# A change to a kernel

A Trainium2 kernel in Tile. Each change is traced through the code before it is run; then its result is given, and at the end why.

## The inputs

From the reference program:

~~~python
D_MODEL = 2048
BATCH = 1
SEQ = 256
DEPTH = 1
CHUNK = 64
N_META = 16
Q_BLOCK = 128
EPS = 1e-6
D_SSM = D_MODEL // 2
SSM_GROUP = 16
N_SSM_GROUPS = D_SSM // SSM_GROUP
SSM_STATE = 64
DT_MIN = 1e-3
DT_MAX = 1e-1
MLA_HEADS = 8
QK_NOPE = 128
QK_ROPE = 64
V_HEAD = 128
Q_LORA = 512
KV_LORA = 256
D_ATTN = MLA_HEADS * V_HEAD
ROPE_BASE = 10000.0
D_MIX = D_SSM + D_ATTN
D_IN = D_SSM + Q_LORA + KV_LORA + QK_ROPE
D_FF = 5504
CONV_W = 3
_first_inputs = first_inputs
_narrow_inputs = first_inputs
DEPTH_2 = 2
HEAD_DIM = 128
N_MIXERS = 4
HEADS_PER_MIXER = D_MODEL // HEAD_DIM // N_MIXERS
GROUP_WIDTH = HEADS_PER_MIXER * HEAD_DIM
MIX_WIDTH = N_MIXERS * GROUP_WIDTH
ROPE_THETA = 500000.0
ROPE_FRACTION = 4
NSA_KV_WIDTH = HEAD_DIM
NSA_CMP_BLOCK = 32
NSA_CMP_STRIDE = 16
NSA_CMP_HIDDEN = 256
NSA_SLC_BLOCK = 64
NSA_TOPK = 16
NSA_LOCAL_BLOCKS = 2
NSA_WINDOW = 512
DIFF_QK_DIM = HEAD_DIM // 2
D_FF_2 = 5632
CONV_WIDTH = 3
NEG_INF = -1e30
FORCE_SCORE = 1e9
def setup_inputs(seed=0):
    out = dict(first_inputs(seed))
    for name, value in second_inputs(seed + 1).items():
        if name != "x":
            out[name + "_2"] = value
    return out
def setup_inputs(seed=0):
    import zlib
    import numpy as np
    out = dict(_drawn_inputs(seed))
    spreads = {}
    factors = {'lam_re': 3.229,
     'norm_mix_pre_2': 8.0,
     'norm_mix_post_2': 8.0,
     'norm_mlp_pre_2': 8.0,
     'norm_mlp_post_2': 8.0,
     'nsa_pe_k_2': 8.0,
     'nsa_pe_v_2': 8.0,
     'nsa_cmp_k1_2': 8.0,
     'nsa_cmp_k2_2': 8.0,
     'nsa_cmp_v1_2': 8.0,
     'nsa_cmp_v2_2': 7.11,
     'fox_forget_bias_2': 8.0,
     'diff_lambda_2': 8.0,
     'diff_norm_2': 64.0,
     'mlp_conv_b_2': 28.234}
    for name, (base, spread) in spreads.items():
        noise = np.random.default_rng([zlib.crc32(name.encode()), seed]).standard_normal(out[name].shape)
        drawn = base * np.exp(spread * noise) if base else spread * noise
        out[name] = jnp.asarray(drawn.astype(out[name].dtype))
    for name, factor in factors.items():
        out[name] = (out[name] * factor).astype(out[name].dtype)
    return out
~~~

## The kernel

This version passes the check below. Parts that the changes do not touch are left out, as marked.

~~~python
import math
from collections import deque
from contextlib import ExitStack
import numpy as np
import concourse.bass as bass
import concourse.tile as tile
from concourse import mybir
import concourse._compat as _compat
def _quiet(msg, *args, **kwargs):
    kwargs.pop("level", None)
_compat.warn_once_per_call_stack = _quiet
_compat.log.warn_once_per_call_stack = _quiet
# ... lines 13 to 15 left out
OP = mybir.AluOpType
# ... lines 17 to 19 left out
NEG = -1e30
D = 2048
L = 272
LQ = 258
S = 256
CB = 16
NP1 = 43
NP2 = 44
# ... lines 28 to 64 left out
    return np.ascontiguousarray(np.stack(out), dtype=np.float32)
# ... lines 66 to 70 left out
A_SEQ = [0, 3, 1, 2]
# ... lines 72 to 102 left out
    return np.ascontiguousarray(np.stack(out), dtype=np.float32)
# ... lines 104 to 110 left out
def _consts1():
# ... lines 112 to 127 left out
    mm = np.full((128, 128), NEG, f)
# ... lines 129 to 131 left out
    return np.ascontiguousarray(np.concatenate([C, Sn, R.T, mA, mB, mm, iota], 1), dtype=f)
C1 = dict(cos=(0, 272), sin=(272, 544), R=(544, 672), mask=(672, 1088), mm=(1088, 1216), iota=(1216, 1488))
def _consts2():
# ... lines 135 to 137 left out
    parts = []
# ... lines 139 to 143 left out
    for t in range(2):
        nk = 128 * (t + 1)
        kk = nk - 1 - np.arange(nk)
# ... lines 147 to 178 left out
    at, off = {}, 0
    for n, a in parts:
        at[n] = (off, off + a.shape[1])
        off += a.shape[1]
    return np.ascontiguousarray(np.concatenate([a for _, a in parts], 1), dtype=f), at
_C2, C2 = _consts2()
def layout(i):
# ... lines 186 to 197 left out
    cw = np.concatenate([i["conv_w"][0], i["conv_b"]], 0)
# ... lines 199 to 214 left out
    for l in range(2):
        g2.append(np.concatenate([_cols(i[n][l]) for n in (
            "norm_mix_pre_2", "norm_mix_post_2", "norm_mlp_pre_2", "norm_mlp_post_2", "diff_norm_2")], 1))
# ... lines 218 to 222 left out
        cw = np.concatenate([i["mlp_conv_w_2"][l], i["mlp_conv_b_2"][l][None]], 0)
# ... lines 224 to 232 left out
class _Model:
    def __init__(self):
        self.wr, self.rd, self.alias = {}, {}, {}
    def keys(self, ap):
# ... lines 237 to 239 left out
        lo = ap.offset % pitch if pitch > 1 else ap.offset
        hi = lo
# ... lines 242 to 247 left out
    def run(self, clk, eng, outs, ins, cost, done=60.0):
# ... lines 249 to 268 left out
        self.model, self.pool, self.name, self.bufs, self.n = model, pool, name, bufs, {}
    def tile(self, shape, dt, name, bufs=None):
        t = self.pool.tile(shape, dt, name=name, **({} if bufs is None else dict(bufs=bufs)))
        c = self.n.get(name, 0)
        self.n[name] = c + 1
        self.model.alias[t.name] = (self.name, name, c % (bufs or self.bufs))
        return t
class _Engine:
    def __init__(self, k, eng, name):
        self.k, self.eng, self.name = k, eng, name
        self.clk = 0.0
        self.set = None
    def cost(self, name, out, ins, kw, a):
# ... lines 282 to 292 left out
        c += 93.0 * sum(not isinstance(kw.get(x, 0.0), (int, float)) for x in ("scale", "bias", "accum_out"))
# ... lines 294 to 298 left out
    def __getattr__(self, name):
        f = getattr(self.eng, name)
        def call(out, *a, **kw):
# ... lines 302 to 304 left out
            if name == "tensor_tensor_reduce":
                outs.append(ins.pop())
# ... lines 307 to 309 left out
class _Side:
    def __init__(self, gen):
        self.gen, self.ready, self.done = gen, 0.0, False
class Kern:
    NRAW = 5
    NQ = 8
    def __init__(self, ctx, tc, A, out, parts, taps):
        self.ctx, self.tc, self.nc, self.A, self.out, self.taps = ctx, tc, tc.nc, A, out, taps or {}
        nc = self.nc
        self.t = 0.0
        self.sides = []
        self.model = _Model()
        self.V = _Engine(self, nc.vector, "V")
        self.G = _Engine(self, nc.gpsimd, "G")
# ... lines 324 to 329 stand in the diff
        per = A["w2"].shape[0] // 2
        for l in range(2):
            if "l%d" % l in parts:
                for u in range(per):
                    units.append((A["w2"][l * per + u], 1088 if 8 <= u < 12 else 2048))
        self.units = units
        self.nl = self.ns = self.np = 0
        self.raws, self.ready = {}, deque()
        p = self.keep = self.pool("keep")
        self.X = p.tile([128, 16, L], F32, name="X")
        self.xp = self.pool("xp")
        self.xh, self.xl = [None] * 16, [None] * 16
        self.ident = p.tile([128, 128], F32, name="ident")
        self.ones = p.tile([128, 2], F32, name="ones")
        self.mhalf = p.tile([128, 4], F32, name="mhalf")
        self.wraw = self.pool("wraw", self.NRAW)
        self.wh = self.pool("wh", self.NQ)
        self.wl = self.pool("wl", self.NQ)
        self.work = self.pool("work", 2)
# ... lines 349 to 351 left out
        self.B = [self.P2[b // 2][:, b % 2] for b in range(8)]
    def pool(self, name, bufs=1, st=None, **kw):
        return _Pool(self.model, (st or self.ctx).enter_context(self.tc.tile_pool(name=name, bufs=bufs, reuse_waits="tile", **kw)), name, bufs)
    def slot(self, name, c, dt=F32R):
        pool = self.xp if name[0] == "x" else self.yp
        return pool.tile([128, L], dt, name="%s%d" % (name, c))
    def newx(self, c):
        self.xh[c], self.xl[c] = self.slot("xh", c), self.slot("xl", c)
        return self.xh[c], self.xl[c]
# ... lines 361 to 379 left out
    def side(self, gen):
        s = _Side(gen)
        self.sides.append(s)
        return s
    def run_until(self, cond):
        while not cond():
            self.pump()
            if not cond():
                self.t += 100
    def after(self, *engines, extra=150):
        return max([e.clk for e in engines]) + extra - self.t
    def mm(self, out, lhsT, rhs, start=True, stop=True, n=None, **kw):
        n = n or out.shape[-1]
        c = max(107.0, n / 2.4) * (4 if lhsT.dtype == F32 else 1)
        if "tile_position" in kw:
            c /= 4
        self.t = self.model.run(self.t, "P", [out], [lhsT, rhs], c)
        self.nc.tensor.matmul(out, lhsT, rhs, start=start, stop=stop, skip_group_check=True, **kw)
# ... lines 398 to 401 left out
    def load_ahead(self, upto):
        while self.nl < min(upto, 2 * len(self.units)):
# ... lines 404 to 406 left out
            r = self.wraw.tile([128, 1024], F32, name="wr")
            self.nc.sync.dma_start(r[:, :F], ap[:, j * F:(j + 1) * F])
            self.dclk = self.model.run(self.dclk, "D", [r[:, :F]], [], 1.43 * F, 1900.0)
            self.raws[self.nl] = (r, F)
            self.nl += 1
    def split(self):
        u, j = divmod(self.ns, 2)
        if u >= 2 * len(self.units):
            return False
        self.load_ahead(u + self.NRAW)
        r, F = self.raws[u]
        f = F // 2
        h = self.wh.tile([128, 512], F32R, name="wh")
        l = self.wl.tile([128, 512], F32R, name="wl")
        src = r[:, j * f:(j + 1) * f]
        self.H.activation(h[:, :f], src, AF.Copy)
        self.V.tensor_tensor(l[:, :f], src, h[:, :f].bitcast(F32), OP.subtract)
        self.ready.append((h, l))
        self.ns += 1
        if j == 1:
# ... lines 427 to 436 stand in the diff
        self.t = self.model.run(self.t, "P", [acc], [wh, wl, xh, xl], 3 * max(109.0, n / 2.4))
        nc.tensor.matmul(acc, wh, xh, start=start, stop=False, skip_group_check=True)
        nc.tensor.matmul(acc, wl, xh, start=False, stop=False, skip_group_check=True)
        nc.tensor.matmul(acc, wh, xl, start=False, stop=stop, skip_group_check=True)
    def acc4(self, b, n):
        if n > 256:
            return [self.B[b + a][:, :n] for a in range(4)]
# ... lines 444 to 449 stand in the diff
            h, l = self.next()
            xh, xl = xs(k)
            for a in range(4):
                c = slice(a * 128, a * 128 + 128)
                self.mm3(acc[a], h[:, c], l[:, c], xh, xl,
# ... lines 455 to 473 stand in the diff
            h, l = self.next()
            for t in range(2):
                ts = slice(t * 128, t * 128 + 128)
                self.mm3(acc[t], xh[k][:, ts], xl[k][:, ts], h[:, :f], l[:, :f], k == 0, k == 15)
            self.pump()
        return acc
    def split_act(self, hi, lo, src, gain):
        if gain is None:
            self.H.activation(hi, src, AF.Copy)
            self.V.tensor_tensor(lo, src, hi.bitcast(F32), OP.subtract)
        else:
            self.H.activation(hi, src, AF.Copy, scale=gain)
            self.V.scalar_tensor_tensor(lo, src, gain, hi.bitcast(F32), OP.mult, OP.subtract)
    def square(self, acc, src, first, eng=None):
        if first:
# ... lines 489 to 510 stand in the diff
    def now(self, gen):
        s = _Side(gen)
        while not s.done:
            self._step(s)
            if not s.done and not callable(s.ready):
                self.t = max(self.t, s.ready)
    def start(self):
        nc = self.nc
        nc.vector.memset(self.ones, 1.0)
        nc.vector.memset(self.mhalf, -0.5)
    def block1(self):
        nc, A = self.nc, self.A
        V, G, H = self.V, self.G, self.H
# ... lines 524 to 526 left out
        for c in range(4):
            (nc.sync if c % 2 == 0 else nc.scalar).dma_start(self.X[:, 4 * c:4 * c + 4], hT[:, 4 * c:4 * c + 4])
# ... lines 529 to 532 left out
        gn = dict(mix=g[:, 0:16], ffn=g[:, 16:32], fin=g[:, 32:48], qa=g[:, 48:52], kva=g[:, 52:54],
# ... lines 534 to 547 left out
        Xf = self.X.rearrange("p c n -> p (c n)")
        vv = Xf[:, 0:3072].rearrange("p (t n) -> p t n", t=3)
        qpe = Xf[:, 3072:3072 + 4 * LQ].rearrange("p (a n) -> p a n", a=4)
        kn, qn = [None] * 8, [None] * 8
        kpe = sp.tile([128, L], F32, name="kpe")
        rB = sp.tile([128, L], F32, name="rB1")
        acc0 = self.work.tile([128, L], F32, name="acc")
        def chunk(c):
            xc = self.X[:, c]
            self.split_act(*self.newx(c), xc, gn["mix"][:, c:c + 1])
            self.square(acc0, xc, c == 0)
        state = dict(u=0, s5=0, c=0)
        def pre(i):
            while state["c"] < min(16, 2 * i + 4):
                chunk(state["c"])
                state["c"] += 1
        xs272 = lambda k, a: (self.xh[k], self.xl[k])
        xs258 = lambda k, a: (self.xh[k][:, 14:L], self.xl[k][:, 14:L])
        tg = [0]
        def banks():
            tg[0] ^= 1
            return [self.B[2 * tg[0]], self.B[2 * tg[0] + 1]]
        s5 = self.side(self.s5(sp, sp2, s5p, cc, u, ysm, gn, state))
        two = lambda ap: ap.rearrange("p (j r) -> p r j", r=2)
# ... lines 572 to 578 stand in the diff
        for t in range(0, 8, 2):
            acc = [b[:, :L] for b in banks()]
            self.pair(acc, 16, xs272, pre if t == 0 else None)
            if t == 0:
                ev["first"] = self.side(first_evac(acc))
            else:
                if t == 2:
                    self.run_until(lambda: ev["first"].done)
                for a in range(2):
                    V.tensor_tensor(two_(u[t + a]), two(acc[a]), two(rB), OP.mult)
                state["u"] = t + 2
        accq = self.work.tile([128, L], F32, name="acc")
        qa_ = [(self.slot("yh", 8 + c), self.slot("yl", 8 + c)) for c in range(4)]
        qah = lambda c: (qa_[c][0][:, :LQ], qa_[c][1][:, :LQ])
        for t in range(0, 4, 2):
            acc = [b[:, :LQ] for b in banks()]
            self.pair(acc, 16, xs258)
            for a in range(2):
                raw = self.work.tile([128, L], F32, name="ra")[:, :LQ]
                V.tensor_tensor(raw, acc[a], rB[:, 14:L], OP.mult)
                self.square(accq[:, :LQ], raw, t + a == 0)
                self.split_act(*qah(t + a), raw, gn["qa"][:, t + a:t + a + 1])
# ... lines 601 to 607 stand in the diff
        acc = [b[:, :L] for b in banks()]
        self.pair(acc, 16, xs272)
        for a in range(2):
            raw = self.work.tile([128, L], F32, name="ra")
# ... lines 612 to 618 stand in the diff
            for kk in range(4):
                k = 4 * i + kk
                c = slice(kk * 128, kk * 128 + 128)
                self.mm3(acc, h[:, c], l[:, c], self.xh[k], self.xl[k], k == 0, k == 15)
            self.pump()
        V.tensor_tensor(kpe, acc, rB, OP.mult)
        def rope(dst, n, c0):
            yield self.after(V)
            bank = self.B[7][:, :n]
            self.mm(bank, cc["R"], dst)
            a = self.work.tile([128, L], F32, name="ra")[:, :n]
            V.tensor_tensor(a, bank, cc["sin"][:, c0:c0 + n], OP.mult)
            G.tensor_tensor(dst, dst, cc["cos"][:, c0:c0 + n], OP.mult)
            V.tensor_tensor(dst, dst, a, OP.add)
        ropes = [self.side(rope(kpe, L, 0))]
        xq = lambda k, a: qah(k)
        for t in range(0, 12, 2):
            acc = [b[:, :LQ] for b in banks()]
            self.pair(acc, 4, xq)
            if t == 0:
                self.run_until(lambda: sq_.done)
            for a in range(2):
                if t < 8:
                    qn[t + a] = self.slot("xl", 8 + t + a, F32)
                dst = qn[t + a][:, :LQ] if t < 8 else qpe[:, t - 8 + a]
                V.tensor_tensor(dst, acc[a], rqB[:, :LQ], OP.mult)
                if t >= 8:
                    ropes.append(self.side(rope(dst, LQ, 14)))
        xk = lambda k, a: kvh(k)
        for t in range(0, 8, 2):
            acc = [b[:, :L] for b in banks()]
            self.pair(acc, 2, xk)
            if t == 0:
                self.run_until(lambda: sk_.done)
            for a in range(2):
                kn[t + a] = self.slot("xh", 8 + t + a, F32)
                V.tensor_tensor(kn[t + a], acc[a], rkB, OP.mult)
        wid = (128, 128, 16)
        for hf in range(2):
            accs = [self.B[b] for b in ((0, 1, 2) if hf == 0 else (3, 0, 1))]
            for k in range(2):
                h, l = self.next()
                kh, kl = kvh(k)
                for t in range(3):
                    ts = slice(128 * t, 128 * t + wid[t])
                    self.mm3(accs[t][:wid[t], :], kh[:, ts], kl[:, ts], h, l, k == 0, k == 1)
                self.pump()
            for t in range(3):
                w = wid[t]
                H.activation(vv[:w, t, hf * 512:hf * 512 + 512], accs[t][:w, :], AF.Copy, scale=rkt[:w, t:t + 1])
        self.run_until(lambda: all(r.done for r in ropes))
# ... lines 670 to 676 stand in the diff
        xo = lambda base: (lambda k, a: (yh[base + k][:, :LQ], yl[base + k][:, :LQ]))
        for t in range(0, 16, 2):
            acc = [b[:, :LQ] for b in banks()]
            self.pair(acc, 8, xo(8))
            if t == 0:
                self.run_until(lambda: sb_.done)
            for a in range(2):
                tmp = self.work.tile([128, L], F32, name="ra")[:, :LQ]
                xc = self.X[:, t + a, 14:L]
                V.tensor_tensor(tmp, acc[a], rbB[:, :LQ], OP.mult)
                G.tensor_tensor(xc, xc, tmp, OP.add)
        self.run_until(lambda: s5.done)
        acca = self.work.tile([128, L], F32, name="acc")[:, :LQ]
        def gsplit(c):
            a, b = self.newx(c)
            H.activation(ysm[c], ysm[c], AF.Gelu_apprx_tanh)
            self.split_act(a[:, :LQ], b[:, :LQ], ysm[c][:, 14:L], None)
        state["c"] = 0
        def gpre(i):
            while state["c"] < min(8, i + 3):
                gsplit(state["c"])
                state["c"] += 1
        for gq in range(2):
            acc = self.s4(4 * gq, range(8), lambda k: (self.xh[k][:, :LQ], self.xl[k][:, :LQ]), LQ, gpre if gq == 0 else None)
            for a in range(4):
                j = 4 * gq + a
                sg = self.work.tile([128, L], F32, name="ra")[:, :LQ]
                H.activation(sg, acc[a], AF.Sigmoid, bias=gn["bglu"][:, j:j + 1])
                ya = self.work.tile([128, L], F32, name="ra")[:, :LQ]
                V.tensor_tensor(ya, sg, ysm[j][:, 14:L], OP.mult)
                yh[j] = self.slot("yl", 4) if j == 0 else self.slot("yh", j - 1)
                yl[j] = self.slot("yh", 7) if j == 0 else self.slot("yl", j - 1 if j < 5 else j)
# ... lines 709 to 715 stand in the diff
            self.pair(acc, 8, xo(0))
            if t == 0:
                self.run_until(lambda: sa_.done)
            for a in range(2):
                c = t + a
                tmp = self.work.tile([128, L], F32, name="ra")[:, :LQ]
                xc = self.X[:, c, 14:L]
                V.tensor_tensor(tmp, acc[a], raB[:, :LQ], OP.mult)
                V.tensor_tensor(xc, xc, tmp, OP.add)
                self.square(accf, xc, c == 0)
                a_, b_ = self.newx(c)
                self.split_act(a_[:, :LQ], b_[:, :LQ], xc, gn["ffn"][:, c:c + 1])
        mx.close()
        ff = ExitStack()
        fp = self.pool("f1", 1, ff)
        fp2 = self.pool("f1b", 2, ff)
        hh = fp.tile([128, NP1, S], F32, name="hh")
# ... lines 733 to 739 stand in the diff
            acc = [b[0][:, :LQ], b[1][:, :S]]
            self.pair(acc, 16, xf)
            if j == 0:
                self.run_until(lambda: sf_.done)
            gt = fp2.tile([128, LQ], F32, name="gt")
            V.tensor_tensor(gt, acc[0], rfB[:, :LQ], OP.mult)
            vt = fp2.tile([128, S], F32, name="vt")
            V.tensor_tensor(vt, acc[1], rfB[:, 2:LQ], OP.mult)
            cv = self.conv(fp2, gt, cw[:, j], "cv")
# ... lines 749 to 763 stand in the diff
        ff.close()
        return upd
    def conv(self, pool, u, w, name):
        V = self.V
        n = u.shape[-1] - 2
        cv = pool.tile([128, S], F32, name=name)
        V.tensor_scalar(cv, u[:, 2:2 + n], w[:, 2:3], w[:, 3:4], OP.mult, OP.add)
        V.scalar_tensor_tensor(cv, u[:, 1:1 + n], w[:, 1:2], cv, OP.mult, OP.add)
        V.scalar_tensor_tensor(cv, u[:, 0:n], w[:, 0:1], cv, OP.mult, OP.add)
        return cv
    def hsplit(self, pool, hh, k):
        a = pool.tile([128, S], F32R, name="hhh", bufs=5)
# ... lines 776 to 783 stand in the diff
            xh, xl = q.popleft()
            for j in range(4):
                h, l = self.next()
                for a in range(4):
                    c = slice(a * 128, a * 128 + 128)
                    self.mm3(acc[4 * j + a], h[:, c], l[:, c], xh, xl, k == 0 and a % 2 == 0, False)
                self.pump()
        self.dacc, self.dq = acc, q
# ... lines 792 to 808 stand in the diff
        prm = sp.tile([128, 16, 32], F32, name="s5prm")
        P = [prm[:, a] for a in range(16)]
        lre, lim, ldt = s5p[:, 0:32], s5p[:, 32:64], s5p[:, 64:96]
        dt, r, th, n, sn, cs, t0, t1, fre, fim, fr, r2, gre, gim, lr, li = P
        e = self.small.tile([128, 2], F32, name="e")
        V.memset(e, math.e)
        eb = e[:, 0:1].to_broadcast([128, 32])
        G.tensor_tensor(dt, eb, ldt, OP.pow)
        V.tensor_tensor(t0, lre, dt, OP.mult)
        V.tensor_tensor(th, lim, dt, OP.mult)
        G.tensor_tensor(r, eb, t0, OP.pow)
# ... lines 820 to 822 left out
        V.tensor_scalar(n, n, M, None, OP.subtract)
# ... lines 824 to 831 left out
        H.activation(t0, fr, AF.Sin, scale=0.5 * sc)
        H.activation(sn, fr, AF.Sin, scale=sc)
# ... lines 834 to 861 left out
        def weights():
            b4 = lambda ap: ap.rearrange("p (j c) -> p j c", j=4)
            for ct in range(8):
# ... lines 865 to 890 left out
                bank = self.B[7]
# ... lines 892 to 921 left out
        ps = self.P2[2]
# ... lines 923 to 940 left out
        for s in range(16):
# ... lines 942 to 983 left out
            if b == 1:
                yield self.after(G)
                BT, C, m = wts[ct]
                bank = self.B[6]
                self.mm(bank[:, 0:J], m, u[ct][:, 0:J], True, False)
                for o, wi, n_ in ((0, 2, J - 1), (J, 0, J)):
                    for ri in range(2):
                        for j in range(4):
                            rows = slice(32 * j, 32 * j + 32)
                            src = h4[j % 2][ri][:, J * (j // 2):J * (j // 2) + n_]
# ... lines 994 to 1001 left out
    def mla(self, sp, cc, qn, qpe, kn, kpe, vv, yh, yl, accb, gain):
        V, G, H, nc = self.V, self.G, self.H, self.nc
        scale = 1.0 / math.sqrt(192.0)
# ... lines 1005 to 1026 left out
        bank = self.B[0]
        self.mm(bank[:16, 0:128], qm, k8, True, False)
        self.mm(bank[:16, 0:128], zq, km, False, True)
        V.tensor_tensor_reduce(z, bank[:16, 0:128], cc["mm"][:16], -scale, BIG, OP.add, OP.min, s[:, 0:1])
        H.activation(z, z, AF.Exp, bias=s[:, 0:1], scale=-1.0, accum_out=s[:, 1:2])
# ... lines 1032 to 1036 left out
        def head(h, ln):
# ... lines 1038 to 1054 left out
            yield self.after(V)
# ... lines 1056 to 1061 left out
            H.activation(pt0[:, 2:258], b[:, 0:256], AF.Copy)
            V.tensor_copy(pt1[:, 128:256], b[:, 256:384])
            V.tensor_copy(pt1[:16, 0:128], a[:16, 0:128])
            H.activation(pt2[:16], a[:16, 128:256], AF.Copy)
            yield self.after(V, H)
            hs = slice(128 * h, 128 * h + 128)
            O = a[:, 0:LQ]
            self.mm(O, vv[:, 0, hs], pt0, True, False)
            self.mm(O[:, 2:258], vv[:, 1, hs], pt1, False, False)
            self.mm(O[:, 130:258], vv[:16, 2, hs], pt2[:16], False, True)
            yh[8 + h], yl[8 + h] = self.slot("yh", 8 + h), self.slot("yl", 8 + h)
            self.split_act(yh[8 + h][:, :LQ], yl[8 + h][:, :LQ], O, gain[:, h:h + 1])
            self.square(accb, O, h == 0)
            yield 300
        def lanes(i):
            for h in range(i, 8, 2):
                yield from head(h, lane[i])
        ss = [self.side(lanes(0)), self.side(lanes(1))]
        self.run_until(lambda: all(s.done for s in ss))
    def layer(self, l, upd, last):
        nc, A = self.nc, self.A
        V, G, H = self.V, self.G, self.H
        g = self.g2[l]
# ... lines 1085 to 1110 stand in the diff
        yl = yp.tile([128, 12, S], F32R, name="yl2")
        def ys(k, a=0):
            if 8 <= k < 12:
                return self.xl[k - 8][:, :S], self.xl[k - 4][:, :S]
            k = k if k < 8 else k - 4
            return yh[:, k], yl[:, k]
        c2t = yp.tile([128, A["c2"].shape[1]], F32, name="c2t")
# ... lines 1118 to 1121 left out
        G.memset(self.tb, 0.0)
        G.memset(self.pc, 0.0)
        at = ExitStack()
        sp = self.pool("a1_", 1, at)
        sp2 = self.pool("a2_", 2, at)
        lp = self.pool("a4_", 4, at)
        self.lp, self.sp, self.sp2 = lp, sp, sp2
        a2 = sp.tile([128, 836], F32, name="a2t")
        nc.gpsimd.dma_start(a2, A["a2"][l])
# ... lines 1131 to 1137 stand in the diff
        sides = {}
        q = sp2.tile([128, 4, S], F32, name="q")
        qr = sp2.tile([128, 4, S], F32, name="k")
# ... lines 1141 to 1147 stand in the diff
        f_ = self.side(first(accs))
        accs = self.s4(bk(), range(16), xs, S)
        self.run_until(lambda: f_.done)
        for a in range(4):
            V.tensor_tensor(aux[:, a], accs[a], rB, OP.mult)
        sides["cmp"] = self.side(self.compress(E, aux))
        sides["rk"] = self.side(self.rope(aux[:, 2:4], aux[:, 2:4], 2, "A"))
        vsw = sp2.tile([128, 2, 512], F32, name="v")
        accs = self.m2(bk(), self.xh, self.xl, 272)
        for t in range(2):
            H.activation(vsw[:, t, :272], accs[t], AF.Copy, scale=rt[:, t:t + 1])
        self.gates(E, vsw)
        sides["A"] = [self.side(s) for s in self.mix_a(E, q, qr, aux, vsw, sides)]
        def proj(scale):
# ... lines 1162 to 1164 left out
            for dst, sc in ((q, scale), (k, None)):
                accs = self.s4(bk(), range(16), xs, S)
                for a in range(4):
                    if sc is None:
                        V.tensor_tensor(dst[:, a], accs[a], rB, OP.mult)
                    else:
                        V.scalar_tensor_tensor(dst[:, a], accs[a], sc, rB, OP.mult, OP.mult)
                yield dst
            accs = self.m2(bk(), self.xh, self.xl, 512)
            H.activation(v[:, 0], accs[0], AF.Copy, scale=rt[:, 0:1])
            V.tensor_scalar(v[:, 1], accs[1], rt[:, 1:2], None, OP.mult)
            yield v
        it = proj(None)
        dq = next(it)
        rq = self.side(self.rope(dq, dq, 4, "D"))
        dk = next(it)
        rk = self.side(self.rope(dk, dk, 4, "D"))
        dv = next(it)
        ok = lambda: rq.done and rk.done
        sides["D"] = [self.side(s) for s in self.mix_d(E, dq, dk, dv, ok)]
        self.run_until(lambda: all(s.done for s in sides["A"]))
        it = proj(128.0 ** -0.5)
        bq, bkk, bv = next(it), next(it), next(it)
        sides["B"] = [self.side(s) for s in self.mix_b(E, bq, bkk, bv)]
        self.run_until(lambda: all(s.done for s in sides["D"]))
        it = proj(128.0 ** -0.5)
        cq, ck, cv = next(it), next(it), next(it)
        sides["C"] = [self.side(s) for s in self.mix_c(E, cq, ck, cv)]
        b0, b1 = 0, 2
        for i, m in enumerate(A_SEQ):
            self.run_until(lambda: all(s.done for s in sides["ADBC"[i]]))
            for b in (b0, b1):
                a01 = self.s4(b, range(4 * m, 4 * m + 4), ys, S, None, i == 0, i == 3)
        for c in range(16):
# ... lines 1199 to 1234 stand in the diff
        ff = ExitStack()
        fp = self.pool("f2", 1, ff)
        fp2 = self.pool("f2b", 2, ff)
        hh = fp.tile([128, NP2, S], F32, name="hh2")
        cw = fp.tile([128, 2 * NP2, 4], F32, name="cw2")
        nc.gpsimd.dma_start(cw, A["cw2"][l].rearrange("p (a b) -> p a b", b=4))
        rfB = fp.tile([128, S], F32, name="rfB2")
# ... lines 1242 to 1280 stand in the diff
        V, G = self.V, self.G
        c2 = self.c2
        bc = lambda ap: ap[:, None, :].to_broadcast([128, 2, S])
        yield self.after(V)
        for i in range(0, n, 2):
            b = yield from self.take(1)
            ps = self.B[b[0]]
            self.mm(ps, c2("R" + kind), src[:, i:i + 2])
            t = self.sp.tile([128, 2, S], F32, name="rt")
            V.tensor_tensor(t, ps.rearrange("p (a n) -> p a n", a=2), bc(c2("sin" + kind)), OP.mult)
            G.tensor_tensor(dst[:, i:i + 2], src[:, i:i + 2], bc(c2("cos" + kind)), OP.mult)
# ... lines 1292 to 1295 left out
    def take(self, n):
        while len(self.free) < n:
# ... lines 1298 to 1300 left out
    def gates(self, E, vsw):
        V, H = self.V, self.H
        sp = self.sp
        gt = sp.tile([128, 2, 12], F32, name="gt2")
        H.activation(gt, vsw[:, :, 256:268], AF.Exp, scale=-1.0)
# ... lines 1306 to 1312 left out
        H.activation(a, a, AF.Exp, scale=-1.0)
        H.activation(a, a, AF.Ln, bias=1.0)
        V.scalar_tensor_tensor(x, x, 0.0, a, OP.min, OP.subtract)
        E["logf"] = x
    def compress(self, E, aux):
        V, G, H, nc = self.V, self.G, self.H, self.nc
# ... lines 1319 to 1321 left out
        for w in range(2):
            pe = a2[:, 260 + 32 * w:292 + 32 * w]
            src = aux[:, w]
# ... lines 1325 to 1353 left out
        ps = self.B[b[0]]
# ... lines 1355 to 1369 left out
    def probs(self, bank, q, k, z, sm, scale, mul=None, bias=None):
        V, H = self.V, self.H
# ... lines 1372 to 1388 left out
        V = self.V
        V.tensor_scalar(z[:, 0:128], z[:, 0:128], sm[:, 4:5], None, OP.mult)
        V.tensor_scalar(z[:, 128:384], z[:, 128:384], sm[:, 5:6], None, OP.mult)
    def turn(self, bank, z, pt, mask=None):
# ... lines 1393 to 1401 left out
    def mix_a(self, E, q, qr, aux, vsw, sides):
        V, G, H = self.V, self.G, self.H
        sp, c2 = self.sp, self.c2
        scale = 128.0 ** -0.5
        gates = E["gates"]
        done = {}
# ... lines 1408 to 1462 left out
    def mix_c(self, E, q, k, v):
        V, H = self.V, self.H
        ready = {}
# ... lines 1466 to 1499 left out
        V, H = self.V, self.H
# ... lines 1501 to 1528 left out
    def mix_d(self, E, q, k, v, ok):
        V, G, H = self.V, self.G, self.H
        sp = self.sp
        scale = 64.0 ** -0.5
# ... lines 1533 to 1586 left out
    def block2(self, parts, upd):
        nc, A = self.nc, self.A
        self.g2 = []
        for l in range(2):
            self.g2.append(self.keep.tile([128, 65], F32, name="g2_%d" % l))
            nc.gpsimd.dma_start(self.g2[l], A["g2"][l])
        for l in range(2):
            if "l%d" % l in parts:
                upd = self.layer(l, upd, l == 1 or "l1" not in parts)
# ... lines 1596 to 1600 left out
def build(tc, A, out, parts=("b1", "l0", "l1"), taps=None, x_in=None):
    nc = tc.nc
    with ExitStack() as ctx:
# ... lines 1604 to 1606 left out
        if "b1" in parts:
            upd = k.block1()
        else:
            nc.gpsimd.dma_start(k.ident, A["ident"])
            nc.gpsimd.dma_start(k.X[:, :, CB:L], x_in.rearrange("p (c n) -> p c n", c=16))
            upd = None
# ... lines 1613 to 1627 left out
~~~

## The check

Each version is built for the chip and then run in the instruction-level simulator with its race detector on. The run must end, and the outputs must be finite and agree with the reference within bounds. A version can fail by a data race, a semaphore race, a deadlock, NaN or inf, wrong values, a read of memory that it has not written, or a refusal by the build. The simulator fills memory that was never written with NaN and refuses most reads of bytes that still belong to an earlier tile. Tile gives a tile its slot at its first write; tiles of one tag take their slots in the order in which the code first writes them, while other ready work may be reordered; a deadlock over slots is found when the kernel is built.

## Change 1, to the kernel above

~~~diff
--- before.py
+++ after.py
@@ -324,6 +324,8 @@
         self.H = _Engine(self, nc.scalar, "H")
         self.dclk = 0.0
         self.free = [4, 5, 6, 7]
+        self.order = [2, 3, 0, 1]
+        self.lead = self.NQ - 1
         units = []
         if "b1" in parts:
             units += [(A["w1"][u], 2048) for u in range(A["w1"].shape[0])]
@@ -427,10 +429,34 @@
             del self.raws[u]
         return True
     def next(self):
-        while self.ns < self.np + self.NQ - 1 and self.split():
-            pass
+        n = 0
+        while self.ns < self.np + self.lead and self.split():
+            n += 1
+            if n == 2 and self.ns > self.np:
+                break
         self.np += 1
         return self.ready.popleft()
+    def several(self, n):
+        while self.ns < self.np + n:
+            self.split()
+        self.np += n
+        return [self.ready.popleft() for _ in range(n)]
+    def fill(self, n):
+        while n and self.ns < self.np + self.NQ and self.split():
+            n -= 1
+    def staged(self, n, *stages):
+        for i in range(n + len(stages) - 1):
+            for s in reversed(range(len(stages))):
+                if 0 <= i - s < n:
+                    stages[s](i - s)
+            yield i
+    def lead_in(self, gen, ahead):
+        n = [0]
+        def pre(i):
+            self.lead = max(2, self.NQ - 1 - i)
+            while n[0] < i + ahead and next(gen, None) is not None:
+                n[0] += 1
+        return pre
     def mm3(self, acc, wh, wl, xh, xl, start, stop):
         nc = self.nc
         n = acc.shape[-1]
@@ -444,6 +470,8 @@
         return [self.B[b + a // 2][:, (a % 2) * 256:(a % 2) * 256 + n] for a in range(4)]
     def s4(self, b, ks, xs, n, pre=None, start=True, stop=True):
         acc = self.acc4(b, n)
+        if not pre:
+            self.lead = self.NQ - 1
         for i, k in enumerate(ks):
             if pre:
                 pre(i)
@@ -455,19 +483,28 @@
                          start and i == 0 and (n > 256 or a % 2 == 0), stop and i == len(ks) - 1)
             self.pump()
         return acc
-    def pair(self, accs, nk, xs, pre=None, same_bank=False):
-        for i in range(nk // 2):
+    def pair(self, accs, nk, xs, pre=None, same_bank=False, tail=0, evac=None):
+        def part(w, i, a):
+            h, l = w
+            for kk in range(2):
+                k = 2 * i + kk
+                o = kk * 256 + a * 128
+                xh, xl = xs(k, a)
+                self.mm3(accs[a], h[:, o:o + 128], l[:, o:o + 128], xh, xl,
+                         k == 0 and not (same_bank and a), k == nk - 1)
+        for i in range(nk // 2 - tail):
             if pre:
                 pre(i)
-            h, l = self.next()
-            for kk in range(2):
-                k = 2 * i + kk
-                for a in range(2):
-                    o = kk * 256 + a * 128
-                    xh, xl = xs(k, a)
-                    self.mm3(accs[a], h[:, o:o + 128], l[:, o:o + 128], xh, xl,
-                             k == 0 and not (same_bank and a), k == nk - 1)
+            w = self.next()
+            for a in range(2):
+                part(w, i, a)
             self.pump()
+        if tail:
+            ws = self.several(tail)
+            for a in range(2):
+                for i in range(tail):
+                    part(ws[i], nk // 2 - tail + i, a)
+                evac(a)
     def m2(self, b, xh, xl, f, pre=None):
         acc = [self.B[b + t][:, :f] for t in range(2)]
         for k in range(16):
@@ -489,22 +526,41 @@
             self.H.activation(acc, src, AF.Square)
         else:
             n = acc.shape[-1]
-            sq = self.work.tile([128, L], F32, name="sq")
+            sq = self.work.tile([128, L], F32, name="sq", bufs=3)
             self.H.activation(sq[:, :n], src, AF.Square)
             (eng or self.G).tensor_tensor(acc, acc, sq[:, :n], OP.add)
-    def stats(self, acc, n, nfeat, bank, rB, r_tok=None):
+    def sumsq(self, count, n, eng):
+        acc = self.work.tile([128, L], F32, name="acc")[:, :n]
+        parts, t = [acc], {}
+        def sq(c, src):
+            t[c] = acc if c == 0 else self.work.tile([128, L], F32, name="sq", bufs=3)[:, :n]
+            self.H.activation(t[c], src, AF.Square)
+        def add(c):
+            if c == count - 1:
+                parts.append(t[c])
+            elif c > 0:
+                eng.tensor_tensor(acc, acc, t[c], OP.add)
+        return parts, sq, add
+    def turnaround(self, gen):
+        next(gen)
+        self.fill(4)
+        self.now(gen)
+    def stats(self, accs, n, nfeat, bank, rB, r_tok=None, wait=()):
+        if wait:
+            yield self.after(*wait)
         nt = -(-n // 128)
         r = r_tok if r_tok is not None else self.small.tile([128, 4], F32, name="rtok")
         ms = self.small.tile([128, 4], F32, name="ms")
         w = [min(128, n - 128 * t) for t in range(nt)]
         for t in range(nt):
-            self.mm(bank[:w[t], t:t + 1], acc[:, 128 * t:128 * t + w[t]], self.ones[:, 0:1])
+            for i, acc in enumerate(accs):
+                self.mm(bank[:w[t], t:t + 1], acc[:, 128 * t:128 * t + w[t]], self.ones[:, 0:1], i == 0, i == len(accs) - 1)
         full = sum(x == 128 for x in w)
         spans = [(128, 0, full)] + ([(w[-1], full, full + 1)] if full < nt else [])
         for p, a, b in spans:
             self.V.tensor_scalar(ms[:p, a:b], bank[:p, a:b], 1.0 / nfeat, EPS, OP.mult, OP.add)
             self.G.tensor_tensor(r[:p, a:b], ms[:p, a:b], self.mhalf[:p, a:b], OP.pow)
-        yield 1900
+        yield self.after(self.G)
         for t in range(nt):
             self.tr(bank[:, 64 + 128 * t:64 + 128 * t + w[t]], r[:w[t], t:t + 1].to_broadcast([w[t], 128]))
         self.H.activation(rB[:, :n], bank[:, 64:64 + n], AF.Copy)
@@ -572,7 +628,7 @@
         two_ = lambda ap: ap.rearrange("p (r j) -> p r j", r=2)
         ev = {}
         def first_evac(acc):
-            yield from self.stats(acc0, L, D, self.B[7], rB)
+            yield from self.stats([acc0], L, D, self.B[7], rB, wait=(V, G))
             for a in range(2):
                 V.tensor_tensor(two_(u[a]), two(acc[a]), two(rB), OP.mult)
             state["u"] = 2
@@ -601,7 +657,7 @@
         rqB = sp.tile([128, L], F32, name="rqB")
         rkB = sp.tile([128, L], F32, name="rkB")
         rkt = sp.tile([128, 4], F32, name="rkt")
-        sq_ = self.side(self.stats(accq[:, :LQ], LQ, 512, self.B[7], rqB))
+        sq_ = self.side(self.stats([accq[:, :LQ]], LQ, 512, self.B[7], rqB, wait=(V, G)))
         acck = self.work.tile([128, L], F32, name="acc")
         kv_ = [(self.slot("yh", 12 + c), self.slot("yl", 12 + c)) for c in range(2)]
         kvh = lambda c: kv_[c]
@@ -612,7 +668,7 @@
             V.tensor_tensor(raw, acc[a], rB, OP.mult)
             self.square(acck, raw, a == 0)
             self.split_act(*kvh(a), raw, gn["kva"][:, a:a + 1])
-        sk_ = self.side(self.stats(acck, L, 256, self.B[7], rkB, rkt))
+        sk_ = self.side(self.stats([acck], L, 256, self.B[7], rkB, rkt, wait=(V, G)))
         acc = banks()[0][:, :L]
         for i in range(4):
             h, l = self.next()
@@ -670,7 +726,7 @@
         accb = self.work.tile([128, L], F32, name="acc")[:, :LQ]
         self.mla(sp, cc, qn, qpe, kn, kpe, vv, yh, yl, accb, gn["oattn"])
         rbB = sp.tile([128, L], F32, name="rbB")
-        sb_ = self.side(self.stats(accb, LQ, 1024, self.B[3], rbB))
+        sb_ = self.side(self.stats([accb], LQ, 1024, self.B[3], rbB, wait=(V, G)))
         for c in range(4):
             nc.gpsimd.dma_start(self.X[:, 4 * c:4 * c + 4], hT[:, 4 * c:4 * c + 4])
         tg[0] = 1
@@ -709,7 +765,7 @@
                 self.square(acca, ya, j == 0, V)
                 self.split_act(yh[j][:, :LQ], yl[j][:, :LQ], ya, gn["ossm"][:, j:j + 1])
         raB = sp.tile([128, L], F32, name="rqB")
-        sa_ = self.side(self.stats(acca, LQ, 1024, self.B[7], raB))
+        sa_ = self.side(self.stats([acca], LQ, 1024, self.B[7], raB, wait=(V, G)))
         accf = self.work.tile([128, L], F32, name="acc")[:, :LQ]
         for t in range(0, 16, 2):
             acc = [b[:, :LQ] for b in banks()]
@@ -733,7 +789,7 @@
         cw = fp.tile([128, NP1, 4], F32, name="cw1")
         nc.gpsimd.dma_start(cw, A["cw1"].rearrange("p (a b) -> p a b", b=4))
         rfB = fp.tile([128, L], F32, name="rfB")
-        sf_ = self.side(self.stats(accf, LQ, D, self.B[7], rfB))
+        sf_ = self.side(self.stats([accf], LQ, D, self.B[7], rfB, wait=(V, G)))
         xf = lambda k, a: (self.xh[k][:, 2 * a:LQ], self.xl[k][:, 2 * a:LQ])
         for j in range(NP1):
             b = banks()
@@ -749,15 +805,16 @@
             sg = fp2.tile([128, S], F32, name="sg")
             H.activation(sg, cv, AF.Silu)
             G.tensor_tensor(hh[:, j], sg, vt, OP.mult)
-        self.down(fp2, hh, NP1)
-        accx = self.work.tile([128, L], F32, name="acc")[:, :S]
-        rxB = self.work.tile([128, L], F32, name="rP")
+        self.down(fp2, hh, NP1, tg[0])
+        rxB = self.work.tile([128, L], F32, name="rP", bufs=1)
+        parts, sq, add = self.sumsq(16, S, G)
         def ev1(c, ps):
             xc = self.X[:, c, CB:L]
             V.tensor_tensor(xc, xc, ps, OP.add)
-            self.square(accx, xc, c == 0, V)
+            sq(c, xc)
+            add(c)
         self.down_tail(fp2, hh, NP1, ev1)
-        self.now(self.stats(accx, S, D, self.B[0], rxB))
+        self.turnaround(self.stats(parts, S, D, self.B[4], rxB))
         def upd(c):
             xc = self.X[:, c, CB:L]
             V.scalar_tensor_tensor(xc, xc, gn["fin"][:, c:c + 1], rxB[:, :S], OP.mult, OP.mult)
@@ -776,8 +833,9 @@
         b = pool.tile([128, S], F32R, name="hhl", bufs=5)
         self.split_act(a, b, hh[:, k], None)
         return a, b
-    def down(self, pool, hh, n):
-        acc = [self.B[a // 2][:, (a % 2) * 256:(a % 2) * 256 + S] for a in range(16)]
+    def down(self, pool, hh, n, last):
+        self.order = [2, 3, 1 - last, last]
+        acc = [a for g in self.order for a in self.acc4(2 * g, S)]
         q = deque([self.hsplit(pool, hh, 0)])
         for k in range(n - 4):
             q.append(self.hsplit(pool, hh, k + 1))
@@ -792,17 +850,17 @@
     def down_tail(self, pool, hh, n, evac):
         acc = self.dacc
         xs = [self.dq.popleft()]
-        pend = None
+        while len(xs) < 4:
+            xs.append(self.hsplit(pool, hh, n - 4 + len(xs)))
         for j in range(4):
-            for i in range(4):
-                if len(xs) < 4:
-                    xs.append(self.hsplit(pool, hh, n - 4 + len(xs)))
-                h, l = self.next()
-                for a in range(4):
-                    c = slice(a * 128, a * 128 + 128)
+            ws = self.several(4)
+            for a in range(4):
+                c = slice(a * 128, a * 128 + 128)
+                for i, (h, l) in enumerate(ws):
                     self.mm3(acc[4 * j + a], h[:, c], l[:, c], *xs[i], False, i == 3)
-            for a in range(4):
                 evac(4 * j + a, acc[4 * j + a])
+            if j < 3:
+                self.fill(4)
     def s5(self, sp, sp2, s5p, cc, u, ys, gn, state):
         V, G, H, nc = self.V, self.G, self.H, self.nc
         J = L // 2
@@ -1085,26 +1143,21 @@
         g_mix, g_mixp, g_mlp, g_mlpp, dn = g[:, 0:16], g[:, 16:32], g[:, 32:48], g[:, 48:64], g[:, 64:65]
         st = ExitStack()
         S_ = S
-        acc = self.work.tile([128, L], F32, name="acc")[:, :S]
-        prog = dict(c=0)
-        def prep(gain, accx):
-            def f(c):
-                if upd_[0]:
-                    upd_[0](c)
+        def prep(upd, gain):
+            parts, sq, add = self.sumsq(16, S, G)
+            def up(c):
+                if upd:
+                    upd(c)
+            def hi(c):
                 xc = self.X[:, c, CB:L]
-                a, b = self.newx(c)
-                self.split_act(a[:, :S], b[:, :S], xc, gain[:, c:c + 1])
-                self.square(accx, xc, c == 0)
-            return f
-        def pre_of(f):
-            prog["c"] = 0
-            def pre(i):
-                while prog["c"] < min(16, i + 3):
-                    f(prog["c"])
-                    prog["c"] += 1
-            return pre
-        upd_ = [upd]
-        pre = pre_of(prep(g_mix, acc))
+                a, _ = self.newx(c)
+                H.activation(a[:, :S], xc, AF.Copy, scale=gain[:, c:c + 1])
+                sq(c, xc)
+            def lo(c):
+                V.scalar_tensor_tensor(self.xl[c][:, :S], self.X[:, c, CB:L], gain[:, c:c + 1], self.xh[c][:, :S].bitcast(F32), OP.mult, OP.subtract)
+                add(c)
+            return parts, self.lead_in(self.staged(16, up, hi, lo), 5)
+        acc, pre = prep(upd, g_mix)
         xs = lambda k: (self.xh[k][:, :S], self.xl[k][:, :S])
         yp = self.pool("y2", 1, st)
         yh = yp.tile([128, 12, S], F32R, name="yh2")
@@ -1131,7 +1184,7 @@
         rB = sp.tile([128, S], F32, name="rB2")
         rt = sp.tile([128, 4], F32, name="rt2")
         E = dict(l=l, a2=a2, ys=ys, dn=dn)
-        tg = [1]
+        tg = [self.order[3]]
         def bk():
             tg[0] ^= 1
             return 2 * tg[0]
@@ -1141,7 +1194,7 @@
         aux = sp.tile([128, 4, S], F32, name="aux")
         accs = self.s4(bk(), range(16), xs, S, pre)
         def first(accs):
-            yield from self.stats(acc, S, D, self.B[7], rB, rt)
+            yield from self.stats(acc, S, D, self.B[7], rB, rt, wait=(V, G))
             for a in range(4):
                 V.tensor_tensor(q[:, a], accs[a], rB, OP.mult)
             yield from self.rope(qr, q, 4, "A")
@@ -1199,36 +1252,48 @@
             self.tap("y%d_%d" % (l, c), ys(c)[0].bitcast(F32))
         at.close()
         mixed = [None] * 16
-        accm = self.work.tile([128, L], F32, name="acc")[:, :S]
+        parts, sq, add = self.sumsq(16, S, G)
         def evm(c, ps):
             mixed[c] = self.slot("xh", c, F32)[:, :S]
-            H.activation(mixed[c], ps, AF.Copy)
-            self.square(accm, ps, c == 0, V)
-        for gi in range(2):
-            for a, ps in enumerate(self.acc4(2 * gi, S)):
-                evm(4 * gi + a, ps)
+            if c < 15:
+                H.activation(mixed[c], ps, AF.Copy)
+            sq(c, ps)
+            if c == 15:
+                H.activation(mixed[c], ps, AF.Copy)
+        def evms():
+            for c in range(8):
+                evm(c, (self.acc4(0, S) + self.acc4(2, S))[c])
+                yield 900
+                add(c)
+        ev = self.side(evms())
         accs = []
         for m in A_SEQ:
-            accs = self.s4(0, range(4 * m, 4 * m + 4), ys, S, None, m == A_SEQ[0], m == A_SEQ[-1])
-        for a in range(4):
-            evm(8 + a, accs[a])
+            accs = self.s4(4, range(4 * m, 4 * m + 4), ys, S, None, m == A_SEQ[0], m == A_SEQ[-1])
+        self.run_until(lambda: ev.done)
         for p in range(2):
-            ab = [self.B[2 + p][:, 256 * a:256 * a + 256] for a in range(2)]
-            self.pair(ab, 16, ys, None, True)
-            for a in range(2):
+            ab = [self.B[6 + p][:, 256 * a:256 * a + 256] for a in range(2)]
+            def evp(a):
                 evm(12 + 2 * p + a, ab[a])
-        rmB = self.work.tile([128, L], F32, name="rP")[:, :S]
-        self.now(self.stats(accm, S, D, self.B[0], rmB))
+                add(12 + 2 * p + a)
+            if p == 0:
+                def eva():
+                    for a in range(4):
+                        evm(8 + a, accs[a])
+                        yield 900
+                        add(8 + a)
+                ev = self.side(eva())
+            self.pair(ab, 16, ys, None, True, 4, evp)
+            if p == 0:
+                self.run_until(lambda: ev.done)
+        rmB = self.work.tile([128, L], F32, name="rP", bufs=1)[:, :S]
+        self.turnaround(self.stats(parts, S, D, self.B[0], rmB))
         def upd2(c):
             xc = self.X[:, c, CB:L]
             t = self.work.tile([128, L], F32, name="ra")[:, :S]
             V.scalar_tensor_tensor(t, mixed[c], g_mixp[:, c:c + 1], rmB, OP.mult, OP.mult)
-            V.tensor_tensor(xc, xc, t, OP.add)
-        upd_[0] = upd2
+            (V if c < 4 or c % 2 == 0 else G).tensor_tensor(xc, xc, t, OP.add)
         st.close()
-        accf = self.work.tile([128, L], F32, name="acc")[:, :S]
-        fpre = prep(g_mlp, accf)
-        pre = pre_of(fpre)
+        accf, pre = prep(upd2, g_mlp)
         tg[0] = 1
         first_accs = self.s4(bk(), range(16), xs, S, pre)
         self.tap("xm%d" % l, self.X[:, :, CB:L])
@@ -1242,39 +1307,54 @@
         pads = [fp.tile([128, LQ], F32, name="pad%d" % i) for i in range(4)]
         for pd in pads:
             G.memset(pd[:, 0:2], 0.0)
-        sf = self.side(self.stats(accf, S, D, self.B[7], rfB))
+        sf = self.side(self.stats(accf, S, D, self.B[7], rfB, wait=(V, G)))
         npad = [0]
         def evac(t, accs):
+            yield 0
+            pd = []
+            for a in range(4):
+                pd.append(pads[npad[0] % 4])
+                npad[0] += 1
+                V.tensor_tensor(pd[a][:, 2:LQ], accs[a], rfB, OP.mult)
+                if a % 2:
+                    yield 0
             for i in range(2):
                 j = t + i
                 cvs = []
                 for a in range(2):
-                    pd = pads[npad[0] % 4]
-                    npad[0] += 1
-                    V.tensor_tensor(pd[:, 2:LQ], accs[2 * i + a], rfB, OP.mult)
-                    cvs.append(self.conv(fp2, pd, cw[:, j + NP2 * a], "cv%d" % a))
+                    cvs.append(self.conv(fp2, pd[2 * i + a], cw[:, j + NP2 * a], "cv%d" % a))
+                    yield 0
                 H.activation(cvs[0], cvs[0], AF.Gelu_apprx_tanh)
                 G.tensor_tensor(hh[:, j], cvs[0], cvs[1], OP.mult)
+                yield 0
+        evs = deque()
         for t in range(0, NP2, 2):
+            if len(evs) > 1:
+                e = evs.popleft()
+                self.run_until(lambda: e.done)
             accs = first_accs if t == 0 else self.s4(bk(), range(16), xs, S)
             if t == 0:
                 self.run_until(lambda: sf.done)
-            evac(t, accs)
-        self.down(fp2, hh, NP2)
+            evs.append(self.side(evac(t, accs)))
+        self.down(fp2, hh, NP2, tg[0])
         yo = [None] * 16
-        accy = self.work.tile([128, L], F32, name="acc")[:, :S]
-        ryB = self.work.tile([128, L], F32, name="rP")[:, :S]
+        ryB = self.work.tile([128, L], F32, name="rP", bufs=1)[:, :S]
+        parts, sq, add = self.sumsq(16, S, G)
         def evy(c, ps):
             yo[c] = self.slot("xh", c, F32)[:, :S]
-            H.activation(yo[c], ps, AF.Copy)
-            self.square(accy, ps, c == 0, V)
+            if c < 15:
+                H.activation(yo[c], ps, AF.Copy)
+            sq(c, ps)
+            add(c)
+            if c == 15:
+                H.activation(yo[c], ps, AF.Copy)
         self.down_tail(fp2, hh, NP2, evy)
-        self.now(self.stats(accy, S, D, self.B[0], ryB))
+        self.turnaround(self.stats(parts, S, D, self.B[4], ryB))
         def upd3(c):
             xc = self.X[:, c, CB:L]
             t = self.work.tile([128, L], F32, name="ra")[:, :S]
             V.scalar_tensor_tensor(t, yo[c], g_mlpp[:, c:c + 1], ryB, OP.mult, OP.mult)
-            (V if c % 2 == 0 or not last else G).tensor_tensor(xc, xc, t, OP.add)
+            (V if c < 4 or c % 2 == 0 else G).tensor_tensor(xc, xc, t, OP.add)
         ff.close()
         return upd3
     def rope(self, dst, src, n, kind):
~~~

### Trace

1. The diff in order.
- `__init__` adds `order=[2,3,0,1]` and `lead=NQ-1=7`.
- `next` splits at most two per call. `several`, `fill`, `staged` and `lead_in` are new (tags `wh`, `wl`, `wr`).
- `s4` resets `lead`. `pair` gains `tail` and `evac`.
- `sq` gets bufs=3. `sumsq` and `turnaround` are new. `stats` takes a list of addends and an optional wait.
- block1 `stats` calls are adapted; `rP` gets bufs=1; the final stats go to bank 4.
- `down` takes its bank groups from `order`. `down_tail` finishes one output at a time.
- `layer`: a staged prep, `evms`/`eva` sides, s4 on banks 4-5, pairs on banks 6-7, `evac` as a generator, and some X adds moved to G.

2. Does `next` ever pop an empty queue? With `ns=np`, lead at least 2: the first split gives ns=np+1, the second gives n=2 and ns>np, then break. If ns is already np+8 after a fill, the loop is skipped. One item is always there. At the end of the weights `split` returns False only with nothing more to pop.

3. Can the 8 slots of `wh`/`wl` lock? `several(4)` splits only while ns<np+4, then advances np. In `down_tail` all matmuls on those four are written before `fill(4)`, which stops at ns=np+8. The ninth tile back has all its matmuls already written. In `pair`, `tail=4` has no split between `several` and `part(ws[i], ...)`. At the last layer `fill` ends on `self.split()` False. Whether `several` could spin needs exhausted units; the consumption is still 4 per j and 8 per pair, as before, so the totals match.

4. Is the weight order kept? `pair` with nk=16, tail 4: i=0..3 in the main loop, then units 4..7 in `ws`, index `nk // 2 - tail + i` = 4..7. `down_tail` takes four per j, as the old inner loop did. The order is unchanged.

5. Accumulation bits. For `same_bank`, a=0,k=0 has start True and a=1,k=0 has start False, in bank 6 or 7. The later tail chains carry start False, so finishing a=0 first clears nothing. The Trainium skill (PSUM) says of plain matmuls like these that only a first_mm clears bits, over the whole bank, and stop has no effect. In `down`, `k == 0 and a % 2 == 0` meets `acc4` order: index 4j+0 and 4j+1 share a bank, 4j+2 and 4j+3 the next. This holds.
ACT reads half 0 of bank 6 while PE next writes half 1. Both are slices of one PSUM tensor, and the framework orders same-bank accesses of two engines.

6. Staged prep. Trip i runs lo(i-2), hi(i-1), up(i). pre(0) makes 5 trips: up 0..4, hi 0..3, lo 0..2. k=0 needs xh[0], xl[0], both written. A middle one, pre(7): 12 trips, lo up to 9. pre(13): 18 trips, lo(15) done. Trip 0 yields 0, and the test is `is not None`, so it does not stop early. After 18 trips `next(gen, None)` gives None.
Does hi(c) overwrite `mixed[c]` or `yo[c]` in slot xh c before the update reads it? up(c) is one trip earlier. And X is updated in up(c) before hi(c) and lo(c) read it. `self.xl[c]` in lo is the tile that hi made by `newx`.

7. `sumsq`. t[0] is acc, t[15] is appended to `parts`, the rest are added. The list is returned before it is full; `stats` enumerates it only in its generator body, stepped after `s4` with pre has ended, and lo(15) came at pre(13). So both addends are seen. In prep, add(i-2) precedes sq(i-1): at most two sq tiles are open, of 3. t[15] stays until the stats matmul; no square is printed between.
G adds touch only `acc` and `t[c]`, both SBUF; PSUM sources go to ACT or V.

8. `stats` matmuls: column t gets start at i==0 and stop at the last. Column 1's start clears bits only; column 0 is complete and its data stays. V reads both before `tr` writes columns 64 on, up to 320. Bank 4 was evacuated as group j=0 of `down_tail`; bank 0 in the mixer case by `run_until(lambda: ev.done)`.

9. The evms/eva sides. `evms` evacuates banks 0-3 while s4 writes 4-5, and is complete before `accs` is used. `eva` evacuates 4-5 while the p=0 pair writes 6. The tail has no pump, so evp(0), evp(1) may be written while `eva` is at, say, c=9. Does this break the sum or the tag? The sq sequence is then 9, 12, 13, 10: the fourth needs a slot freed by an earlier one, and add(12), add(13) and add(9) are all written before evm(10). The sum is only reordered. add(15) belongs to p=1, after `run_until`. acc was begun by sq(0) in evms. Sound.

10. The `evac` generator: do later matmuls overwrite accs before V reads are written? In the main loop, before s4 at t, evac t-4 (same banks) is run to its end. It takes 10 steps, and one s4 has 16 pumps, so evac t-4 has normally ended before evac t-2 starts; then `pads` (four, all used by each evac) are not rewritten under unwritten convs. This assumes a pump steps a ready side once.

11. The tightest place: `down(fp2, hh, NP2, tg[0])` after t=42, with evac 42 not begun. Its accs lie in group `last`, written again at k=0, j=3. Pump after j=0: first `yield 0`. After j=1: accs 0,1 read. After j=2: accs 2,3 read. Only then j=3 starts. Three pumps exactly suffice if each pump steps the side; the body of pump is left out. Evac 40 had 16 pumps, so group 1-last is free at j=2. hh rows 42, 43 are read in the tail, about 160 pumps later.

12. Banks at the seams. `down` writes groups 2 and 3 first: sf on bank 7 is done. The next layer has `tg=[self.order[3]]`, so the first s4 uses order[2], evacuated before `last`. Stats on bank 4 do not meet it. Without block1 the order is the default and tg=1, as before. In the MLP tg=1 gives group 0 first; bank 0's stats were read by ACT earlier in program order.

13. Space and `rP`. sq grows by 272*4=1088 bytes, rP shrinks by 1088. With one rP slot: rxB is last read in the first layer's prep, rmB is written later; rmB is last read in the MLP prep, ryB later. No circular wait. hhh/hhl: four live of 5 in `down_tail`.

14. `lead` falls to 2 in prep and is restored in the next s4 without pre; m2 comes after such an s4.

15. Weighing: no printed line gives a fault. The riskiest new access is V's read of the last MLP accs against down's k=0 matmul on group `last`; it is closed by `self.order = [2, 3, 1 - last, last]` with three pumps before it, resting on the unprinted pump. The forecast is a pass; should it fail, wrong values from that place are likeliest.

Verdict before the run: it passes the check (chance of passing: 82 in 100).

### Result

The version passed the check.

## Why change 1 passed

A near version deadlocked:

~~~text
DeadlockException: Deadlock detected!
Tile wh_14151 (needed by I-14153, InstActivation from kernel.py::308) is waiting for a slot of tag 'wh' (without tag= or offset=, a tile's tag is its name) of pool 'wh' (bufs=8); all of that tag's slots are held by wh_14021, wh_14037, wh_14059, wh_14075, wh_14093, wh_14109, wh_14141, wh_14145.
Tile wr_14221 (needed by I-14222, InstDMACopy from kernel.py::410) is waiting for a slot of tag 'wr' (without tag= or offset=, a tile's tag is its name) of pool 'wraw' (bufs=5); all of that tag's slots are held by wr_14019, wr_14057, wr_14091, wr_14139, wr_14149.
[cut]
~~~

From that version to this one:

~~~diff
--- before.py
+++ after.py
@@ -437,4 +437,9 @@
         self.np += 1
         return self.ready.popleft()
+    def several(self, n):
+        while self.ns < self.np + n:
+            self.split()
+        self.np += n
+        return [self.ready.popleft() for _ in range(n)]
     def fill(self, n):
         while n and self.ns < self.np + self.NQ and self.split():
@@ -496,5 +501,5 @@
             self.pump()
         if tail:
-            ws = [self.next() for _ in range(tail)]
+            ws = self.several(tail)
             for a in range(2):
                 for i in range(tail):
@@ -849,5 +854,5 @@
             xs.append(self.hsplit(pool, hh, n - 4 + len(xs)))
         for j in range(4):
-            ws = [self.next() for _ in range(4)]
+            ws = self.several(4)
             for a in range(4):
                 c = slice(a * 128, a * 128 + 128)
@@ -855,4 +860,6 @@
                     self.mm3(acc[4 * j + a], h[:, c], l[:, c], *xs[i], False, i == 3)
                 evac(4 * j + a, acc[4 * j + a])
+            if j < 3:
+                self.fill(4)
     def s5(self, sp, sp2, s5p, cc, u, ys, gn, state):
         V, G, H, nc = self.V, self.G, self.H, self.nc
~~~

The easiest place to break is where four weight tiles are popped before any matmul on them is written. In `down_tail` and the tail of `pair` the last output's matmuls, `a` = 3 or 1, still read all four, and `evac` stands between outputs.

The near version popped them with `[self.next() for _ in range(4)]` (`tail` in `pair`). Each `next` may split up to `self.np + self.lead`, with `lead` 7. Counted from the first popped tile p, the fourth call has np = p+3 and may reach ns = p+10. That is ten `wh` tiles begun in 8 slots before one matmul on p is written. The message fits this, stopping at a ninth tile: `wh_14151`, needed by an InstActivation, waits while eight `wh` tiles hold every slot, and `wr_14221` waits behind five held `wr` tiles. The rest of the cycle is cut. Likely the waiting split on ACT stands before the evacuations, and later matmuls in the same PSUM bank need those evacuations before the weights can be released.

`several` keeps it right: `while self.ns < self.np + n` splits only what the batch lacks, so it adds nothing beyond p+3 and leaves any lead already built as it is. The deciding rule is that a slot is freed only after its tile's readers and given in code order; the code order comes from the check's terms, and the message shows all slots held.

On a chip. No chip run of this version is shown, and a pass in the simulator leaves that open.

The trace in hindsight. The forecast was right. Step 3 decided it: it asked whether 8 slots can lock, and closed it with `several(4)` splitting "only while ns<np+4" and no split before the batch's matmuls. One sentence is false, at the end of step 2: `split` returns False when no weights are left to split, while `ready` can still hold split tiles to pop. The step's conclusion that no pop finds an empty queue does not depend on it. Recounted and agreeing: 18 trips to lo(15), 10 steps of `evac`, 160 pumps in `down` (40 times 4), and 1088 bytes for the `sq` and `rP` exchange. Steps 10 and 11 rested on the left-out body of `pump`. The pass settles their doubt for the simulated program: no wrong values came from the last MLP accumulators. Step 3 did not count what repeated `next` calls would have done, ten tiles against 8 slots, which is the margin `several` protects.

To carry over. When a change pops several ring-buffered tiles before writing the instructions that release them, count the tiles begun by the last pop, prefetch included, against the tag's slots. A prefetch limit safe for one pop at a time can exceed them.
